# A change to a kernel

A Trainium2 kernel in raw Bass. Each change is traced through the code before it is run; then its result is given, and at the end why.

## The inputs

From the reference program:

~~~python
D_MODEL = 1024
BATCH = 1
SEQ = 1024
DEPTH = 1
DEC_BATCH = 8
DEC_SEQ = 4
PAST_LEN = 4096
PAGE_SIZE = 128
N_MEM = 256
EPS = 1e-6
A_HEADS = 8
A_KV_HEADS = 2
A_GROUP = A_HEADS // A_KV_HEADS
A_HD = 64
WINDOW = 128
A_BLOCK = 128
N_BUCKETS = 32
MAX_DISTANCE = 128
B_HEADS = 4
B_DK = 64
B_DV = 128
B_RANK = 16
B_TAU = 16.0
B_CHUNK = 64
C_HEADS = 4
C_HD = 128
P_HEADS = 8
P_NKEYS = 128
P_DKEY = 256
P_TOPK = 16
P_EXPERTS = P_NKEYS * P_NKEYS
P_BLOCK = 256
A_W = A_HEADS * A_HD
A_KVW = A_KV_HEADS * A_HD
B_KW = B_HEADS * B_DK
B_VW = B_HEADS * B_DV
C_W = C_HEADS * C_HD
N_BRANCH = 3
IN_SIZES = (A_W, A_KVW, A_KVW, B_KW, B_KW, B_VW, B_RANK, B_VW, C_W, N_BRANCH * D_MODEL)
IN_OFFSETS = [int(o) for o in np.cumsum(IN_SIZES)[:-1]]
IN_WIDTH = int(sum(IN_SIZES))
kernel_name = 'hybrid_swa_gla_mem_peer_step'
~~~

The reference program's inputs, by name, type and shape:

~~~text
x_prompt: float32 [1, 1024, 1024]
x_sample: float32 [8, 4, 1024]
mem_prompt: float32 [1, 256, 1024]
cache_win_k: float32 [1, 8, 128, 2, 64]
cache_win_v: float32 [1, 8, 128, 2, 64]
state_gla: float32 [1, 8, 4, 64, 128]
cache_mem_k: float32 [1, 8, 256, 4, 128]
cache_mem_v: float32 [1, 8, 256, 4, 128]
norm1_g: float32 [1, 1024]
w_in: float32 [1, 1024, 5904]
b_gates: float32 [1, 3072]
a_qnorm_g: float32 [1, 64]
a_knorm_g: float32 [1, 64]
a_sinks: float32 [1, 8]
rel_bias: float32 [32, 8]
b_gate_w2: float32 [1, 16, 256]
b_gate_b: float32 [1, 256]
b_gn_g: float32 [1, 128]
c_qnorm_g: float32 [1, 128]
c_knorm_g: float32 [1, 128]
mem_norm_g: float32 [1, 1024]
w_mem_kv: float32 [1, 1024, 1024]
w_br_a: float32 [1, 512, 1024]
w_br_b: float32 [1, 512, 1024]
w_br_c: float32 [1, 512, 1024]
w_out: float32 [1, 1024, 1024]
norm2_g: float32 [1, 1024]
peer_wq: float32 [1, 1024, 2048]
peer_k1: float32 [1, 128, 128]
peer_k2: float32 [1, 128, 128]
peer_u: float32 [1, 16384, 1024]
peer_v: float32 [1, 16384, 1024]
~~~

## The kernel

This version passes the check below. Parts that the changes do not touch are left out, as marked.

~~~python
from contextlib import ExitStack
# ... lines 2 to 7 stand in the diff
AX = mybir.AxisListType.X
P = 128
D = 1024
KT = D // P
TP, NB, TS = 1024, 8, 4
T = TP + NB * TS
NMEM = 256
TM = T + NMEM
CH = T // 3
CHUNKS = [(c * CH, (c + 1) * CH) for c in range(3)]
# ... lines 18 to 20 left out
QA, KA, QB, KB, RB, QC, NF = 0, 4, 5, 7, 9, 13, 17
WIN = 128
WK = WIN + TS
EXT = 384
# ... lines 25 to 31 stand in the diff
        self.eng, self.sem, self.n = eng, sem, count
    def __call__(self, ins):
        ins.then_inc(self.sem, 1)
        self.n += 1
        self.eng.wait_ge(self.sem, self.n)
class Mem:
# ... lines 38 to 43 stand in the diff
        @block.sync
        def _(sp):
            n = 0
            def load(dst, src):
                nonlocal n
                sp.dma_start(dst, src).then_inc(loaded, 16)
# ... lines 50 to 52 left out
            load(m.norm2[:], d["norm2_g"])
            load(m.memg[:], d["mem_norm_g"])
            for half in range(2):
                load(m.qg[64 * half:64 * half + 64, :], d["a_qnorm_g"])
                load(m.kg[64 * half:64 * half + 64, :], d["a_knorm_g"])
# ... lines 58 to 63 left out
            for kv in range(2):
                src = bass.AP(tensor=d["a_sinks"].tensor, offset=4 * kv, ap=[[1, 4], [0, 32], [1, 1]])
# ... lines 66 to 68 left out
            sp.wait_ge(loaded, n)
        @block.vector
        def _(dve):
            dve.memset(m.ones[:], 1.0)
            dve.memset(m.eps[:], EPS)
            dve.memset(m.one[:], 1.0)
def bias_by_distance(nc, m, d, sem):
    with ExitStack() as ctx:
        ext = ctx.enter_context(nc.sbuf_tensor("ext", [8, EXT], F32))
        cleared, picked, ready, out, back = (sem(f"bias_{x}") for x in ("cleared", "picked", "ready", "out", "back"))
        with nc.Block() as block:
            @block.tensor
            def _(pe):
                pe.matmul(m.ps[0:8, 0, 0:WIN], m.relb[:], m.const[0:32, C_HOT:C_HOT + WIN],
                          start=True, stop=True).then_inc(picked, 1)
            @block.vector
            def _(dve):
                dve.memset(ext[:], NEG).then_inc(cleared, 1)
                dve.wait_ge(cleared, 1)
                dve.wait_ge(picked, 1)
                dve.tensor_copy(ext[:, P:P + WIN], m.ps[0:8, 0, 0:WIN]).then_inc(ready, 1)
            @block.sync
            def _(sp):
                sp.wait_ge(ready, 1)
                sp.dma_start(d["skew"], ext[:].unsqueeze(1).broadcast_to([8, P, EXT])).then_inc(out, 16)
                sp.wait_ge(out, 16)
                for h in range(8):
                    src = bass.AP(tensor=d["skew"].tensor, offset=h * P * EXT + P - 1, ap=[[EXT - 1, P], [1, 2 * P]])
                    sp.dma_start(m.bias[:, h // 4, h % 4, :], src).then_inc(back, 16)
                    src = bass.AP(tensor=d["skew"].tensor, offset=h * P * EXT + P - 1,
                                  ap=[[0, NB], [EXT - 1, TS], [1, WK]])
                    g = h % 4
                    sp.dma_start(m.bias_s[32 * g:32 * g + 32, h // 4, :], src).then_inc(back, 16)
                sp.wait_ge(back, 16 * 16)
def norm_features(nc, m, sem, tag, src, dst, parts, loads):
    width = src.shape[2]
    spans = [(a, min(a + CH, width)) for a in range(0, width, CH)]
# ... lines 106 to 124 stand in the diff
                act.wait_ge(summed, KT)
                for b, (a, z) in enumerate(spans):
                    act.activation(root[:, a:z], m.ps[:, b, 0:z - a], ACT.Sqrt, bias=m.eps[:, 0:1],
                                   scale=1.0 / D).then_inc(rooted, 1)
            @block.tensor
            def _(pe):
                for k in range(KT):
                    pe.wait_ge(squared, k + 1)
                    for b, (a, z) in enumerate(spans):
                        mm = pe.matmul(m.ps[:, b, 0:z - a], m.ones[:], sq[:, k % 2, a:z],
                                       start=(k == 0), stop=(k == KT - 1))
                    mm.then_inc(summed, 1)
            @block.vector
            def _(dve):
                dve.wait_ge(rooted, len(spans))
                dve.reciprocal(root[:], root[:]).then_inc(inv, 1)
                dve.wait_ge(inv, 1)
                for k in range(KT):
# ... lines 143 to 148 stand in the diff
        wv = ctx.enter_context(nc.sbuf_tensor("wmv", [P, KT, 512], F32))
        k_loaded, v_loaded, done, kept = (sem(f"mkv_{x}") for x in ("k_loaded", "v_loaded", "done", "kept"))
        with nc.Block() as block:
            @block.sync
            def _(sp):
                sp.dma_start(wk[:], d["w_mk"]).then_inc(k_loaded, 16)
                sp.dma_start(wv[:], d["w_mv"]).then_inc(v_loaded, 16)
            @block.tensor
            def _(pe):
                pe.wait_ge(k_loaded, 16)
                for h in range(4):
                    for k in range(KT):
                        mm = pe.matmul(m.ps[:, h, 0:NMEM], wk[:, h, k, :], m.xn[:, k, T:TM], start=(k == 0),
                                       stop=(k == KT - 1))
                    mm.then_inc(done, 1)
                pe.wait_ge(v_loaded, 16)
# ... lines 165 to 170 left out
            def _(act):
# ... lines 172 to 174 left out
                for c in range(2):
                    act.wait_ge(done, 5 + c)
                    act.copy(m.mv[:, c, :], m.ps[:, 4 + c, :]).then_inc(kept, 1)
                act.wait_ge(kept, 2)
                act.dma_start(d["out_mv"].rearrange("(c n) e -> n c e", c=2), m.mv[:]).then_inc(m.stored, 16)
def project(nc, m, d, sem):
    with ExitStack() as ctx:
# ... lines 182 to 184 left out
        w_loaded = [sem("w_loaded0"), sem("w_loaded1")]
# ... lines 186 to 242 left out
def norm_heads(nc, m, d, sem):
    blk, ones = m.const[:, C_BLK:C_BLK + P], m.ones[:]
# ... lines 245 to 251 left out
        def _(sp):
            sp.dma_start(d["out_wk"], m.f[:, KA, TP - WIN:TP]).then_inc(m.stored, 16)
            sp.dma_start(d["out_mk"], m.mk[:]).then_inc(m.stored, 16)
def norm_units(nc, m, sem, tag, units):
    with ExitStack() as ctx:
        sq = ctx.enter_context(nc.sbuf_tensor(f"{tag}_sq", [P, 4, CH], F32))
        rt = ctx.enter_context(nc.sbuf_tensor(f"{tag}_rt", [P, 4, CH], F32))
        squared, summed, rooted, inverted, scaled = (
            sem(f"{tag}_{x}") for x in ("squared", "summed", "rooted", "inverted", "scaled"))
        with nc.Block() as block:
            @block.scalar
            def _(act):
                for u in range(len(units) + 2):
# ... lines 265 to 270 left out
                    if v >= 0:
# ... lines 272 to 275 left out
                        act.activation(rt[:, v % 4, 0:w], m.ps[:, v % 8, 0:w], ACT.Sqrt, bias=m.eps[:, 0:1],
                                       scale=1.0 / units[v][2]).then_inc(rooted, 1)
            @block.tensor
            def _(pe):
                for u, (x, ones, _, _) in enumerate(units):
                    w = x.shape[1]
                    pe.wait_ge(squared, u + 1)
                    if u >= 8:
                        pe.wait_ge(rooted, u - 7)
                    pe.matmul(m.ps[:, u % 8, 0:w], ones, sq[:, u % 4, 0:w], start=True, stop=True).then_inc(summed, 1)
            @block.vector
            def _(dve):
                for u, (x, _, _, gain) in enumerate(units):
                    w = x.shape[1]
                    dve.wait_ge(rooted, u + 1)
                    dve.reciprocal(rt[:, u % 4, 0:w], rt[:, u % 4, 0:w]).then_inc(inverted, 1)
                    dve.wait_ge(inverted, u + 1)
                    dve.scalar_tensor_tensor(x, x, gain[:, 0:1], rt[:, u % 4, 0:w], ALU.mult,
                                             ALU.mult).then_inc(scaled, 1)
def attend_prompt(nc, m, sem, windowed):
    tag = "win" if windowed else "mem"
    units = [(n, kv) for n in range(BLK) for kv in range(2)] if windowed else [(n, 0) for n in range(BLK)]
    scale = 64 ** -0.5 if windowed else P ** -0.5
    ident = m.const[:, C_ID:C_ID + P]
    with ExitStack() as ctx:
# ... lines 301 to 303 left out
        scored, based, chained, maxed, expd, normed, turned, pt_kept, summed, kept = (
            sem(f"{tag}_{x}") for x in
            ("scored", "based", "chained", "maxed", "expd", "normed", "turned", "pt_kept", "summed", "kept"))
        MAXI, NMAX, SUM, SINK, INV = range(5)
        def lo(n):
            return P if windowed and n == 0 else 0
        with nc.Block() as block:
# ... lines 311 to 354 left out
            def _(dve):
                chain = Chain(dve, chained)
                for u in range(len(units) + 1):
                    if u < len(units):
# ... lines 359 to 361 left out
                        raw = m.ps[:, 2 * (u % 2):2 * (u % 2) + 2, :].rearrange("p b (j k) -> p (b j) k", j=2)[:, :, a:256]
# ... lines 363 to 421 left out
    scale = P ** -0.5
# ... lines 423 to 429 left out
        v_loaded, scored, chained, maxed, expd, normed, turned, pt_kept, summed = (
            sem(f"sm_{x}") for x in
            ("v_loaded", "scored", "chained", "maxed", "expd", "normed", "turned", "pt_kept", "summed"))
# ... lines 433 to 486 left out
            def _(act):
                act.wait_ge(maxed, 1)
                act.activation(s[:], s[:], ACT.Exp, bias=st[:, 1:2], scale=scale, accum_out=st[:, 2:3]).then_inc(expd, 1)
                act.wait_ge(turned, 1)
                act.copy(pt, m.ps[:, 4:8, :].rearrange("p b (i r) -> p (b i) r", i=4)).then_inc(pt_kept, 1)
                act.wait_ge(summed, 2)
                act.copy(m.f[:, QC:QC + 4, TP:T], m.ps[:, 0, 0:P].rearrange("p (h r) -> p h r", h=4))
def attend_window_samples(nc, m, d, sem):
    scale = 64 ** -0.5
# ... lines 496 to 503 left out
        loaded, keys, chained, scored, maxed, expd, normed, turned, pt_kept, summed = (
            sem(f"sw_{x}") for x in
            ("loaded", "keys", "chained", "scored", "maxed", "expd", "normed", "turned", "pt_kept", "summed"))
        with nc.Block() as block:
            @block.sync
            def _(sp):
                sp.dma_start(kk[:, :, 0:WIN], d["win_k"]).then_inc(loaded, 16)
                sp.dma_start(cv[:], d["win_v"].rearrange("b s c -> s b c")).then_inc(loaded, 16)
                sp.wait_ge(loaded, 32)
                sp.wait_ge(keys, 2)
                sp.dma_start(d["out_wks"], kk[:, :, TS:WK]).then_inc(m.stored, 16)
                sp.wait_ge(m.stored, m.stores - 16)
# ... lines 516 to 588 left out
            def _(sp):
                sp.dma_start(scan[:], d["scan"].broadcast_to([P, T])).then_inc(scan_loaded, 16)
            @block.tensor
            def _(pe):
                for j in range(2):
                    for c, (a, e) in enumerate(CHUNKS):
                        pe.matmul(m.ps[:, 3 * j + c, 0:CH], m.w2[:, j * P:j * P + P], m.lr[:, a:e],
                                  start=True, stop=True).then_inc(zed, 1)
# ... lines 597 to 619 left out
        spans = [(0, TP // GC, GC, GC // 2 - 1), (TP, NB, TS, 1)]
# ... lines 621 to 679 left out
        def _(act):
            for t in range(NT):
                r = tile_rows(t)
                act.wait_ge(turned, t + 1)
                act.copy(g.kt[0:r, t, :], m.ps[0:r, t % 8, 0:256]).then_inc(kept, 1)
# ... lines 685 to 791 left out
            def _(sp):
                sp.wait_ge(advanced, 1 + 2 * BLK)
                sp.dma_start(d["out_sp"], state[:, (2 * BLK) % 3]).then_inc(m.stored, 16)
                sp.wait_ge(m.stored, m.stores)
def gla_samples(nc, m, g, d, sem):
    with ExitStack() as ctx:
# ... lines 798 to 800 left out
        loaded, scored, masked, inner, outer, copied, split, updated, advanced, out = (
# ... lines 802 to 876 left out
            def _(act):
                act.wait_ge(inner, 1)
                act.wait_ge(outer, 1)
                for e, dst in enumerate((g.aq, g.kl)):
                    ins = act.copy(dst[:, :, cols], m.ps[:, 2, e * 64:e * 64 + 64].rearrange("p (j t) -> p j t", j=2))
                ins.then_inc(copied, 1)
def finish_gla(nc, m, g, d, sem):
    units = [((g.aq, g.kl)[h % 2][:, h // 2, a:z], m.ones[:], P, m.gng) for h in range(4) for a, z in CHUNKS]
    norm_units(nc, m, sem, "glan", units)
    sig, gated = sem("silu_sigmoid"), sem("silu_gated")
# ... lines 887 to 890 left out
            def _(act):
                for h in range(4):
                    if h >= 2:
                        act.wait_ge(gated, h - 1)
                    act.activation(x[:, h % 2], m.f[:, RB + h, :], ACT.Sigmoid).then_inc(sig, 1)
            @block.vector
            def _(dve):
                for h in range(4):
                    dve.wait_ge(sig, h + 1)
                    r = m.f[:, RB + h, :]
                    chain_in = dve.tensor_tensor(r, r, x[:, h % 2], ALU.mult)
                    chain_in.then_inc(gated, 1)
                    dve.wait_ge(gated, h + 1)
                    dve.tensor_tensor(r, r, (g.aq, g.kl)[h % 2][:, h // 2, :], ALU.mult)
def merge(nc, m, d, sem):
    first = (QA, RB, QC)
    with ExitStack() as ctx:
        w = ctx.enter_context(nc.sbuf_tensor("wm_ring", [P, 2, 36, P], F32))
        sg = ctx.enter_context(nc.sbuf_tensor("merge_sg", [P, 4, CH], F32))
        loaded = [sem("wm_loaded0"), sem("wm_loaded1")]
        done, gated, added, multiplied = (sem(f"merge_{x}") for x in ("done", "gated", "added", "multiplied"))
        units = [(j, c, r) for j in range(KT) for c in range(3) for r in range(3)]
        with nc.Block() as block:
            @block.sync
            def _(sp):
                for j in range(KT):
                    if j >= 2:
                        sp.wait_ge(done, 9 * (j - 1))
                    sp.dma_start(w[:, j % 2], d["w_m"][j]).then_inc(loaded[j % 2], 16)
# ... lines 920 to 937 left out
            def _(act):
                for u, (j, c, r) in enumerate(units):
# ... lines 940 to 944 left out
                    act.activation(sg[:, u % 4], m.ps[:, 2 * (u % 4), 0:CH], ACT.Sigmoid,
                                   bias=m.gates_b[:, j, r:r + 1]).then_inc(gated, 1)
            @block.vector
            def _(dve):
                for u, (j, c, r) in enumerate(units):
# ... lines 950 to 953 left out
                    dve.tensor_tensor(x, sg[:, u % 4], m.ps[:, 2 * (u % 4) + 1, 0:CH], ALU.mult).then_inc(multiplied, 1)
                    dve.wait_ge(multiplied, u + 1)
                    if r:
                        dve.tensor_tensor(dst, dst, x, ALU.add).then_inc(added, 1)
                        dve.wait_ge(added, adds(u))
def project_out(nc, m, d, sem):
    with ExitStack() as ctx:
        w = ctx.enter_context(nc.sbuf_tensor("wo_ring", [P, 2, KT, P], F32))
        x_loaded = sem("wo_x_loaded")
        loaded = [sem("wo_loaded0"), sem("wo_loaded1")]
        done, added = sem("wo_done"), sem("wo_added")
        with nc.Block() as block:
            @block.sync
            def _(sp):
                for n in range(KT):
                    if n >= 2:
                        sp.wait_ge(done, 3 * (n - 1))
                    sp.dma_start(w[:, n % 2], d["w_out"][n]).then_inc(loaded[n % 2], 16)
                    if n == 0:
                        sp.dma_start(m.x2[:], d["x"][:, :, 0:T]).then_inc(x_loaded, 16)
            @block.tensor
            def _(pe):
                for n in range(KT):
                    pe.wait_ge(loaded[n % 2], 16 * (n // 2 + 1))
                    for c, (a, z) in enumerate(CHUNKS):
                        u = 3 * n + c
                        if u >= 8:
                            pe.wait_ge(added, u - 7)
                        for k in range(KT):
                            mm = pe.matmul(m.ps[:, u % 8, 0:CH], w[:, n % 2, k, :], m.h[:, k, a:z], start=(k == 0),
# ... lines 984 to 986 left out
            def _(dve):
                dve.wait_ge(x_loaded, 16)
                for n in range(KT):
                    for c, (a, z) in enumerate(CHUNKS):
                        u = 3 * n + c
                        dve.wait_ge(done, u + 1)
                        dve.tensor_tensor(m.x2[:, n, a:z], m.x2[:, n, a:z], m.ps[:, u % 8, 0:CH], ALU.add).then_inc(added, 1)
def choose_experts(nc, m, d, sem):
    NEGK = -3e38
# ... lines 996 to 1002 stand in the diff
        top = sb("ptop", [P, 2, NT, TOPK])
        idx = sb("pidx", [P, 2, NT, TOPK], U32)
        idf = sb("pidf", [P, 2, NT, TOPK])
        cand = sb("pcand", [P, NT, TOPK, TOPK])
        best = sb("pbest", [P, NT, TOPK])
        expo = sb("pexpo", [P, NT, TOPK])
        pos = sb("ppos", [P, NT, TOPK], U32)
# ... lines 1010 to 1017 stand in the diff
        with nc.Block() as block:
            def exp_gates(act, h):
                act.wait_ge(centred, h + 1)
                act.activation(expo[:], expo[:], ACT.Exp).then_inc(expd, 1)
            def gate_sums(h, dve, step, after):
                step(dve.tensor_reduce(tot[:], expo[:], AX, ALU.add))
                after(0)
                step(dve.reciprocal(tot[:], tot[:]))
                after(0)
                step(dve.tensor_tensor(m.gate[:, :, h * TOPK:h * TOPK + TOPK], expo[:],
                                       tot[:].unsqueeze(2).broadcast_to([P, NT, TOPK]), ALU.mult))
                after(0)
            @block.sync
# ... lines 1031 to 1049 stand in the diff
                    for g in range(3):
                        u = 3 * n + g
                        if u >= 2:
                            pe.wait_ge(sc_kept, u - 1)
                        for t in range(4 * g, min(4 * g + 4, NT)):
                            r = tile_rows(t)
                            mm = pe.matmul(m.ps[0:r, 6 + u % 2, (t % 4) * NK:(t % 4) * NK + NK],
                                           q[:, n % 2, t * P:t * P + r], keys[:, n % 2, :], start=True, stop=True)
                        mm.then_inc(scored, 1)
                queries(0)
                pe.wait_ge(keys_loaded, 16)
                for n in range(2 * HEADS):
# ... lines 1062 to 1069 stand in the diff
                    for g in range(3):
                        u = 3 * n + g
                        act.wait_ge(scored, u + 1)
                        r, k = (P, 4) if g < 2 else (T - TP, 1)
                        act.copy(sc[0:r, n % 2, 4 * g:4 * g + k, :],
                                 m.ps[0:r, 6 + u % 2, 0:k * NK].rearrange("p (t k) -> p t k", k=NK)).then_inc(sc_kept, 1)
                def keep_queries(n):
                    act.wait_ge(projected, n + 1)
                    if n >= 2:
                        act.wait_ge(scored, 3 * (n - 1))
# ... lines 1080 to 1087 stand in the diff
                    if n % 2 and n >= 3:
                        exp_gates(act, n // 2 - 1)
                exp_gates(act, HEADS - 1)
# ... lines 1091 to 1156 left out
def build_gate_matrix(nc, m, d, sem):
    with ExitStack() as ctx:
        def sb(name, shape, dt=F32):
            return ctx.enter_context(nc.sbuf_tensor(name, shape, dt))
# ... lines 1161 to 1166 left out
        stored = [sem("gm_stored0"), sem("gm_stored1")]
# ... lines 1168 to 1171 left out
            def _(pe):
                for s in range(3):
                    for t in range(NT):
                        r, u = tile_rows(t), s * NT + t
                        if u >= 8:
                            pe.wait_ge(t_kept, u - 7)
                        pe.transpose(m.ps[:, u % 8, 0:r], srcs[s][0:r, t, :],
                                     m.const[0:r, C_ID:C_ID + r]).then_inc(turned, 1)
            @block.scalar
            def _(act):
                for s in range(3):
                    for t in range(NT):
                        r, u = tile_rows(t), s * NT + t
                        act.wait_ge(turned, u + 1)
                        act.copy(turned_in[:, s, t * P:t * P + r], m.ps[:, u % 8, 0:r]).then_inc(t_kept, 1)
        GROUPS = TBG // 4
        with nc.Block() as block:
            @block.vector
            def _(dve):
                def group(g, first, q):
# ... lines 1192 to 1206 left out
            def _(pe):
                def group(g, first, q):
                    pe.wait_ge(made, g + 1)
                    if not first:
                        pe.wait_ge(copied, g - 1)
                    for i in range(4):
                        mm = pe.matmul(m.ps[:, q, i * P:i * P + P], hot[:, 4 * q + i, :], wgt[:, 4 * q + i, :],
                                       start=True, stop=True)
                    mm.then_inc(used, 1)
                group(0, True, 0)
                group(1, True, 1)
                with pe.Fori(1, T // 8) as i:
                    group(2 * i, False, 0)
                    group(2 * i + 1, False, 1)
            @block.scalar
            def _(act):
                for blk in range(T // TBG):
                    if blk >= 2:
                        act.wait_ge(stored[blk % 2], 16 * (blk // 2))
                    with act.Fori(0, GROUPS // 2) as i:
                        for q in range(2):
                            g = 2 * i + q
                            act.wait_ge(used, g + (blk * GROUPS + 1))
                            act.copy(out[:, blk % 2, :, bass.ds(4 * g, 4)].rearrange("p n t -> p t n"),
                                     m.ps[:, q, :].rearrange("p (t n) -> p t n", t=4)).then_inc(copied, 1)
            @block.sync
# ... lines 1233 to 1345 stand in the diff
        @block.sync
        def _(sp):
            sp.dma_start(d["out_y"], m.x2[:]).then_inc(out, 16)
            sp.wait_ge(out, 16)
            sp.wait_ge(m.stored, m.stores)
def build(nc, d, until=99):
    with ExitStack() as ctx:
        m = Mem()
        signals, handles = ExitStack(), []
        def sem(name):
            handles.append(signals.enter_context(nc.semaphore(name)))
            return handles[-1]
# ... lines 1358 to 1360 left out
                def _(sp):
                    for x in handles:
                        sp.sem_clear(x)
            signals.close()
            handles.clear()
        def sb(stack, name, shape, dt=F32):
            return stack.enter_context(nc.sbuf_tensor(name, shape, dt))
        m.ps = ctx.enter_context(nc.psum_tensor("ps", [P, 8, 512], F32))
        m.const, m.ones = sb(ctx, "const", [P, C_END]), sb(ctx, "ones", [P, P])
        m.norm2 = sb(ctx, "norm2", [P, KT])
        m.eps, m.one = sb(ctx, "eps", [P, 1]), sb(ctx, "one", [P, 1])
        m.xn = sb(ctx, "xn", [P, KT, TM])
        m.x2 = m.xn[:, :, 0:T]
        m.stored = ctx.enter_context(nc.semaphore("stored"))
        m.stores = 16 * (1 + 1 + NB + 1 + 2 + 1 + 1)
        with ExitStack() as mix:
# ... lines 1377 to 1384 left out
            norm_features(nc, m, sem, "n1", m.xn, m.xn, [(0, T, m.norm1), (T, TM, m.memg)], d["x"])
# ... lines 1386 to 1398 left out
                    m.bias = sb(window, "bias", [P, 2, 4, 256])
# ... lines 1400 to 1416 left out
            merge(nc, m, d, sem)
            project_out(nc, m, d, sem)
        clear_semaphores()
# ... lines 1420 to 1427 stand in the diff
                if until == 9:
                    return m
                build_gate_matrix(nc, m, d, sem)
# ... lines 1431 to 1456 left out
def lay_out(x):
# ... lines 1458 to 1477 left out
    gates = gl.reshape(KT, P, 3, KT, P).transpose(3, 1, 2, 0, 4).reshape(KT, P, 24, P)
# ... lines 1479 to 1482 left out
    a["w_q"] = c(tiles(x["peer_wq"][0]))
# ... lines 1484 to 1500 left out
    a["const"], a["scan"] = constants()
    return a
OUTS = {
# ... lines 1504 to 1510 stand in the diff
    t.update({name: nc.dram_tensor(name, shape, F32).ap() for name, shape in SCRATCH.items()})
    return t
def kernel(**inputs):
# ... lines 1514 to 1520 left out
    y = np.asarray(r["out_y"]).transpose(2, 1, 0).reshape(T, D)
# ... lines 1522 to 1534 left out
~~~

## The check

Each version is built for the chip and then run in the instruction-level simulator with its race detector on. The run must end, and the outputs must be finite and agree with the reference within bounds. A version can fail by a data race, a semaphore race, a deadlock, NaN or inf, wrong values, a read of memory that it has not written, or a refusal by the build. The simulator fills memory that was never written with NaN and refuses most reads of bytes that still belong to an earlier tile. The race detector takes semaphore waits and drains, with what follows from them, as order. Queue order serves between TensorE's matmuls and transposes, except in the row-tile case below; on another engine it does not order a compute instruction's write after an earlier compute instruction's read, whatever the distance. It also counts as data races, when nothing orders them, two engines on one PSUM bank and 32-partition quadrant, reads included; two matmuls from different row tiles of one tiling mode into one bank and quadrant; and two Pool instructions in which different Q7 cores both read or both write the same 16 partitions, the cores being counted from each operand's start partition. A wait on an engine's compute instruction covers its earlier compute instructions. Most reads of SBUF or PSUM bytes last written under another tensor's name are refused, padding included.

## Change 1, to the kernel above

~~~diff
--- before.py
+++ after.py
@@ -2,6 +2,7 @@
 import concourse.bass as bass
 from concourse import mybir
 F32 = mybir.dt.float32
+F32R = mybir.dt.float32r
 U32 = mybir.dt.uint32
 ALU = mybir.AluOpType
 ACT = mybir.ActivationFunctionType
@@ -25,7 +26,7 @@
 GC = 64
 HEADS, TOPK, NK = 8, 16, 128
 NT = BLK + 1
-TBG = 88
+TBG = 48
 C_ID, C_BLK, C_IOTA, C_TRI, C_TRIS, C_OWN, C_SEL, C_HOT, C_END = 0, 128, 256, 384, 448, 480, 488, 496, 624
 class Chain:
     def __init__(self, eng, sem, count=0):
@@ -38,6 +39,10 @@
     pass
 def tile_rows(t):
     return P if t < BLK else T - TP
+def exact_product(pe, out, w, x, first, last):
+    pe.matmul(out, w[0], x[0], start=first, stop=False)
+    pe.matmul(out, w[0], x[1], start=False, stop=False)
+    return pe.matmul(out, w[1], x[0], start=False, stop=last)
 def load_small(nc, m, d, sem):
     loaded = sem("small_loaded")
     with nc.Block() as block:
@@ -106,19 +111,17 @@
     with ExitStack() as ctx:
         sq = ctx.enter_context(nc.sbuf_tensor(f"{tag}_sq", [P, 2, width], F32))
         root = ctx.enter_context(nc.sbuf_tensor(f"{tag}_root", [P, width], F32))
-        x_loaded = [sem(f"{tag}_loaded{k}") for k in range(KT)] if loads else None
+        x_loaded = [sem(f"{tag}_loaded{k}") for k in range(KT)]
         squared, summed, rooted, inv = (sem(f"{tag}_{x}") for x in ("squared", "summed", "rooted", "inverted"))
         with nc.Block() as block:
             @block.sync
             def _(sp):
-                if loads:
-                    for k in range(KT):
-                        sp.dma_start(src[:, k, :], loads[:, k, :]).then_inc(x_loaded[k], 16)
+                for k in range(KT):
+                    sp.dma_start(src[:, k, :], loads[:, k, :]).then_inc(x_loaded[k], 16)
             @block.scalar
             def _(act):
                 for k in range(KT):
-                    if loads:
-                        act.wait_ge(x_loaded[k], 16)
+                    act.wait_ge(x_loaded[k], 16)
                     if k >= 2:
                         act.wait_ge(summed, k - 1)
                     act.activation(sq[:, k % 2, :], src[:, k, :], ACT.Square).then_inc(squared, 1)
@@ -143,6 +146,52 @@
                     for a, z, gain in parts:
                         dve.scalar_tensor_tensor(dst[:, k, a:z], src[:, k, a:z], gain[:, k:k + 1], root[:, a:z],
                                                  ALU.mult, ALU.mult)
+def norm_and_split(nc, m, sem):
+    spans = [(a, min(a + CH, T)) for a in range(0, T, CH)]
+    with ExitStack() as ctx:
+        sq = ctx.enter_context(nc.sbuf_tensor("n2_sq", [P, 2, T], F32))
+        full = ctx.enter_context(nc.sbuf_tensor("n2_full", [P, 2, T], F32))
+        root = ctx.enter_context(nc.sbuf_tensor("n2_root", [P, T], F32))
+        squared, summed, rooted, inv, scaled, high, low = (
+            sem(f"n2_{x}") for x in ("squared", "summed", "rooted", "inverted", "scaled", "high", "low"))
+        with nc.Block() as block:
+            @block.scalar
+            def _(act):
+                for k in range(KT):
+                    if k >= 2:
+                        act.wait_ge(summed, k - 1)
+                    act.activation(sq[:, k % 2, :], m.x2[:, k, :], ACT.Square).then_inc(squared, 1)
+                act.wait_ge(summed, KT)
+                for b, (a, z) in enumerate(spans):
+                    act.activation(root[:, a:z], m.ps[:, b, 0:z - a], ACT.Sqrt, bias=m.eps[:, 0:1],
+                                   scale=1.0 / D).then_inc(rooted, 1)
+                for k in range(KT):
+                    act.wait_ge(scaled, k + 1)
+                    act.copy(m.hn[0][:, k, :], full[:, k % 2, :]).then_inc(high, 1)
+            @block.tensor
+            def _(pe):
+                for k in range(KT):
+                    pe.wait_ge(squared, k + 1)
+                    for b, (a, z) in enumerate(spans):
+                        mm = pe.matmul(m.ps[:, b, 0:z - a], m.ones[:], sq[:, k % 2, a:z],
+                                       start=(k == 0), stop=(k == KT - 1))
+                    mm.then_inc(summed, 1)
+            @block.vector
+            def _(dve):
+                for b, (a, z) in enumerate(spans):
+                    dve.wait_ge(rooted, b + 1)
+                    dve.reciprocal(root[:, a:z], root[:, a:z]).then_inc(inv, 1)
+                dve.wait_ge(inv, len(spans))
+                for k in range(KT + 1):
+                    if k < KT:
+                        if k >= 2:
+                            dve.wait_ge(low, k - 1)
+                        dve.scalar_tensor_tensor(full[:, k % 2, :], m.x2[:, k, :], m.norm2[:, k:k + 1], root[:],
+                                                 ALU.mult, ALU.mult).then_inc(scaled, 1)
+                    if k:
+                        dve.wait_ge(high, k)
+                        dve.tensor_tensor(m.hn[1][:, k - 1, :], full[:, (k - 1) % 2, :],
+                                          m.hn[0][:, k - 1, :].bitcast(F32), ALU.subtract).then_inc(low, 1)
 def project_memory(nc, m, d, sem):
     with ExitStack() as ctx:
         wk = ctx.enter_context(nc.sbuf_tensor("wmk", [P, 4, KT, P], F32))
@@ -996,7 +1045,8 @@
     with ExitStack() as ctx:
         def sb(name, shape, dt=F32):
             return ctx.enter_context(nc.sbuf_tensor(name, shape, dt))
-        w = sb("wq_ring", [P, 2, KT, P])
+        raw = sb("wq_raw", [P, KT, P])
+        w = (sb("wq_high", [P, 2, KT, P], F32R), sb("wq_low", [P, 2, KT, P], F32R))
         keys = sb("keys", [P, 2, NK])
         q = sb("pq", [P, 2, T])
         sc = sb("psc", [P, 2, NT, NK])
@@ -1010,8 +1060,7 @@
         half = sb("phalf", [P, 2, NT, TOPK], U32)
         halff = sb("phalff", [P, 2, NT, TOPK])
         tot = sb("ptot", [P, NT])
-        w_loaded = [sem("wq_loaded0"), sem("wq_loaded1")]
-        keys_loaded = sem("pk_loaded")
+        w_loaded, w_high, w_low, keys_loaded = (sem(f"wq_{x}") for x in ("loaded", "high", "low", "keys_loaded"))
         projected, q_kept, scored, sc_kept, sc_used, seq, centred, expd = (
             sem(f"peer_{x}") for x in
             ("projected", "q_kept", "scored", "sc_kept", "sc_used", "seq", "centred", "expd"))
@@ -1031,19 +1080,19 @@
             def _(sp):
                 sp.dma_start(keys[:], d["keys"]).then_inc(keys_loaded, 16)
                 for n in range(2 * HEADS):
-                    if n >= 2:
-                        sp.wait_ge(projected, n - 1)
-                    sp.dma_start(w[:, n % 2], d["w_q"][n]).then_inc(w_loaded[n % 2], 16)
+                    if n:
+                        sp.wait_ge(w_low, n)
+                    sp.dma_start(raw[:], d["w_q"][n]).then_inc(w_loaded, 16)
             @block.tensor
             def _(pe):
                 def queries(n):
-                    pe.wait_ge(w_loaded[n % 2], 16 * (n // 2 + 1))
+                    pe.wait_ge(w_low, n + 1)
                     if n >= 2:
                         pe.wait_ge(q_kept, n - 1)
                     for c, (a, z) in enumerate(CHUNKS):
                         for k in range(KT):
-                            mm = pe.matmul(m.ps[:, 3 * (n % 2) + c, 0:CH], w[:, n % 2, k, :], m.hn[:, k, a:z],
-                                           start=(k == 0), stop=(k == KT - 1))
+                            mm = exact_product(pe, m.ps[:, 3 * (n % 2) + c, 0:CH], [x[:, n % 2, k, :] for x in w],
+                                               [x[:, k, a:z] for x in m.hn], k == 0, k == KT - 1)
                     mm.then_inc(projected, 1)
                 def scores(n):
                     pe.wait_ge(q_kept, n + 1)
@@ -1062,8 +1111,19 @@
                     if n + 1 < 2 * HEADS:
                         queries(n + 1)
                     scores(n)
+            @block.gpsimd
+            def _(pool):
+                for n in range(2 * HEADS):
+                    pool.wait_ge(w_high, n + 1)
+                    pool.tensor_tensor(w[1][:, n % 2], raw[:], w[0][:, n % 2].bitcast(F32), ALU.subtract).then_inc(w_low, 1)
             @block.scalar
             def _(act):
+                def round_weights(n):
+                    if n < 2 * HEADS:
+                        act.wait_ge(w_loaded, 16 * (n + 1))
+                        if n >= 2:
+                            act.wait_ge(projected, n - 1)
+                        act.copy(w[0][:, n % 2], raw[:]).then_inc(w_high, 1)
                 def keep_scores(n):
                     if n >= 2:
                         act.wait_ge(sc_used, n - 1)
@@ -1080,8 +1140,11 @@
                     ins = act.copy(q[:, n % 2, :].rearrange("p (c t) -> p c t", c=3),
                                    m.ps[:, 3 * (n % 2):3 * (n % 2) + 3, 0:CH])
                     ins.then_inc(q_kept, 1)
+                round_weights(0)
+                round_weights(1)
                 keep_queries(0)
                 for n in range(2 * HEADS):
+                    round_weights(n + 2)
                     if n + 1 < 2 * HEADS:
                         keep_queries(n + 1)
                     keep_scores(n)
@@ -1233,113 +1296,181 @@
             def _(sp):
                 for blk in range(T // TBG):
                     sp.wait_ge(copied, GROUPS * (blk + 1))
-                    sp.dma_start(d["gates"][:, :, blk * TBG:blk * TBG + TBG].rearrange("n p t -> p n t"),
-                                 out[:, blk % 2]).then_inc(stored[blk % 2], 16)
+                    sp.dma_start(d["gates"][blk], out[:, blk % 2]).then_inc(stored[blk % 2], 16)
                 for i in range(2):
                     sp.wait_ge(stored[i], 16 * (T // TBG // 2))
 def run_experts(nc, m, d, sem):
     GR = 2
+    LAST = NK // GR - 1
     with ExitStack() as ctx:
         def sb(name, shape, dt=F32):
             return ctx.enter_context(nc.sbuf_tensor(name, shape, dt))
-        ut = sb("x_u", [P, 2, KT, P])
-        vt = sb("x_v", [P, 2, GR, D])
-        gt = sb("x_g", [P, 2, T])
-        hid = sb("x_h", [P, 2, GR, T])
-        u_loaded, v_loaded, g_loaded = ([sem(f"x_{w}_loaded{i}") for i in range(2)] for w in "uvg")
-        hidden, gelu_done, gated, multiplied, added = (
-            sem(f"x_{x}") for x in ("hidden", "gelu", "gated", "multiplied", "added"))
+        u_raw = sb("x_u", [P, KT, P])
+        u = (sb("x_u_high", [P, GR, KT, P], F32R), sb("x_u_low", [P, GR, KT, P], F32R))
+        v_raw = [m.xn[:, 4 * i:4 * i + 4, T:TM] for i in range(GR)]
+        v = (sb("x_v_high", [P, GR, D], F32R), sb("x_v_low", [P, GR, D], F32R))
+        gates = sb("x_g", [P, T // TBG, GR, TBG])
+        act = sb("x_act", [P, GR, T])
+        split = (sb("x_act_high", [P, 2, GR, T], F32R), sb("x_act_low", [P, 2, GR, T], F32R))
+        u_loaded, g_loaded = sem("x_u_loaded"), sem("x_g_loaded")
+        v_loaded = [sem(f"x_v_loaded{i}") for i in range(GR)]
+        hidden, gelu_done, gated, act_high, act_low, u_high, u_low, v_high, v_low, multiplied, added = (
+            sem(f"x_{x}") for x in ("hidden", "gelu", "gated", "act_high", "act_low", "u_high", "u_low", "v_high",
+                                    "v_low", "multiplied", "added"))
+        def all_groups(eng, group):
+            group(0, 0, True, False, False)
+            group(1, 1, False, True, False)
+            with eng.Fori(1, LAST // 2) as i:
+                group(2 * i, 0, False, False, False)
+                group(2 * i + 1, 1, False, False, False)
+            group(LAST - 1, 0, False, False, False)
+            group(LAST, 1, False, False, True)
         with nc.Block() as block:
             @block.sync
             def _(sp):
-                def group(g, p, first, second):
+                def load_v(n, i, early):
+                    if not early:
+                        sp.wait_ge(v_low, n - 1)
+                    sp.dma_start(v_raw[i], d["v"][bass.ds(n, 1)].rearrange("o p (k e) -> p (o k) e", k=4)).then_inc(v_loaded[i], 16)
+                def group(g, p, first, second, last):
                     for i in range(GR):
                         n = g * GR + i
-                        if not first:
-                            sp.wait_ge(hidden, 3 * (n - 1))
-                        sp.dma_start(ut[:, i], d["u"][bass.ds(n, 1)].rearrange("o p k n -> p (o k) n")).then_inc(u_loaded[i], 16)
-                        if not first:
-                            sp.wait_ge(gated, n - 1)
-                        sp.dma_start(gt[:, i], d["gates"][bass.ds(n, 1)].rearrange("o p t -> p (o t)")).then_inc(g_loaded[i], 16)
-                    if not (first or second):
-                        sp.wait_ge(multiplied, 24 * (g - 1))
-                    sp.dma_start(vt[:, p], d["v"][bass.ds(g * GR, GR)].rearrange("i p e -> p i e")).then_inc(v_loaded[p], 16)
-                group(0, 0, True, False)
-                group(1, 1, False, True)
-                with sp.Fori(1, NK // GR // 2) as i:
-                    group(2 * i, 0, False, False)
-                    group(2 * i + 1, 1, False, False)
-            @block.tensor
-            def _(pe):
-                def hidden_products(g, p, first):
+                        if not (first and i == 0):
+                            sp.wait_ge(u_low, n)
+                        sp.dma_start(u_raw[:], d["u"][bass.ds(n, 1)].rearrange("o p k n -> p (o k) n")).then_inc(u_loaded, 16)
+                        if i == 0:
+                            if not first:
+                                sp.wait_ge(gated, GR * g)
+                            src = bass.AP(tensor=d["gates"].tensor, offset=g * (GR * TBG),
+                                          ap=[[NK * TBG, P], [NK * NK * TBG, T // TBG], [1, GR * TBG]])
+                            sp.dma_start(gates[:].rearrange("p b i t -> p b (i t)"), src).then_inc(g_loaded, 16)
+                        if not (first and i == 0):
+                            load_v(n - 1, 1 - i, first or (second and i == 0))
+                all_groups(sp, group)
+                load_v(NK - 1, 1, False)
+            @block.tensor
+            def _(pe):
+                def hidden_products(g, first):
                     for i in range(GR):
                         n = g * GR + i
-                        pe.wait_ge(u_loaded[i], 16 * (g + 1))
+                        pe.wait_ge(u_low, n + 1)
                         if not first:
                             pe.wait_ge(gelu_done, 3 * (n - 1))
                         for c, (a, z) in enumerate(CHUNKS):
                             for k in range(KT):
-                                mm = pe.matmul(m.ps[:, 3 * i + c, 0:CH], ut[:, i, k, :], m.hn[:, k, a:z],
-                                               start=(k == 0), stop=(k == KT - 1))
+                                mm = exact_product(pe, m.ps[:, 3 * i + c, 0:CH], [x[:, i, k, :] for x in u],
+                                                   [x[:, k, a:z] for x in m.hn], k == 0, k == KT - 1)
                             mm.then_inc(hidden, 1)
-                def output_products(g, p, half, first):
-                    pe.wait_ge(v_loaded[p], 16 * (half + 1))
-                    pe.wait_ge(gated, GR * g + GR)
-                    for u in range(24):
-                        j, c = u // 3, u % 3
+                def output_products(g, p, first):
+                    pe.wait_ge(v_low, GR * g + GR)
+                    pe.wait_ge(act_low, GR * g + GR)
+                    for x in range(24):
+                        j, c = x // 3, x % 3
                         a, z = CHUNKS[c]
-                        if not (first and u < 2):
-                            pe.wait_ge(added, 24 * g + u - 1)
+                        if not (first and x < 2):
+                            pe.wait_ge(added, 24 * g + x - 1)
                         for i in range(GR):
-                            mm = pe.matmul(m.ps[:, 6 + u % 2, 0:CH], vt[:, p, i, j * P:j * P + P], hid[:, p, i, a:z],
-                                           start=(i == 0), stop=(i == GR - 1))
+                            mm = exact_product(pe, m.ps[:, 6 + x % 2, 0:CH], [y[:, i, j * P:j * P + P] for y in v],
+                                               [y[:, p, i, a:z] for y in split], i == 0, i == GR - 1)
                         mm.then_inc(multiplied, 1)
-                hidden_products(0, 0, True)
-                hidden_products(1, 1, False)
-                output_products(0, 0, 0, True)
+                hidden_products(0, True)
+                hidden_products(1, False)
+                output_products(0, 0, True)
                 with pe.Fori(1, NK // GR // 2) as i:
-                    hidden_products(2 * i, 0, False)
-                    output_products(2 * i - 1, 1, i - 1, False)
-                    hidden_products(2 * i + 1, 1, False)
-                    output_products(2 * i, 0, i, False)
-                last = NK // GR - 1
-                output_products(last, 1, last // 2, False)
-            @block.scalar
-            def _(act):
-                def group(g, p, early):
-                    for i in range(GR):
-                        n = g * GR + i
-                        if not early:
-                            act.wait_ge(multiplied, 24 * (g - 1))
-                        for c, (a, z) in enumerate(CHUNKS):
-                            act.wait_ge(hidden, 3 * n + c + 1)
-                            act.activation(hid[:, p, i, a:z], m.ps[:, 3 * i + c, 0:CH], ACT.Gelu).then_inc(gelu_done, 1)
-                group(0, 0, True)
-                group(1, 1, True)
-                with act.Fori(1, NK // GR // 2) as i:
-                    group(2 * i, 0, False)
-                    group(2 * i + 1, 1, False)
+                    hidden_products(2 * i, False)
+                    output_products(2 * i - 1, 1, False)
+                    hidden_products(2 * i + 1, False)
+                    output_products(2 * i, 0, False)
+                output_products(LAST, 1, False)
+            @block.scalar
+            def _(sc):
+                def round_u(n, i, first=False):
+                    sc.wait_ge(u_loaded, 16 * (n + 1))
+                    if not first:
+                        sc.wait_ge(hidden, 3 * (n - 1))
+                    sc.copy(u[0][:, i], u_raw[:]).then_inc(u_high, 1)
+                def round_act(g, p, i, early):
+                    sc.wait_ge(gated, GR * g + i + 1)
+                    if not early:
+                        sc.wait_ge(multiplied, 24 * (g - 1))
+                    sc.copy(split[0][:, p, i], act[:, i]).then_inc(act_high, 1)
+                def round_v(g, i, first):
+                    sc.wait_ge(v_loaded[i], 16 * (g + 1))
+                    if not first:
+                        sc.wait_ge(multiplied, 24 * g)
+                    sc.copy(v[0][:, i].rearrange("p (k e) -> p k e", k=4), v_raw[i]).then_inc(v_high, 1)
+                def gelu(n, i, first):
+                    if not first:
+                        sc.wait_ge(act_low, n - 1)
+                    for c, (a, z) in enumerate(CHUNKS):
+                        sc.wait_ge(hidden, 3 * n + c + 1)
+                        sc.activation(act[:, i, a:z], m.ps[:, 3 * i + c, 0:CH], ACT.Gelu).then_inc(gelu_done, 1)
+                def group(g, p, first, second, last):
+                    n = GR * g
+                    round_u(n + 1, 1, first)
+                    if not first:
+                        round_act(g - 1, 1 - p, 1, second)
+                        round_v(g - 1, 0, second)
+                    gelu(n, 0, first)
+                    if not last:
+                        round_u(n + 2, 0)
+                    round_act(g, p, 0, first or second)
+                    if not first:
+                        round_v(g - 1, 1, second)
+                    gelu(n + 1, 1, first)
+                round_u(0, 0, True)
+                all_groups(sc, group)
+                round_act(LAST, LAST % 2, 1, False)
+                for i in range(GR):
+                    round_v(LAST, i, False)
             @block.gpsimd
             def _(pool):
-                def group(g, p):
+                def group(g):
+                    pool.wait_ge(g_loaded, 16 * (g + 1))
                     for i in range(GR):
-                        n = g * GR + i
-                        pool.wait_ge(g_loaded[i], 16 * (g + 1))
-                        pool.wait_ge(gelu_done, 3 * n + 3)
-                        pool.tensor_tensor(hid[:, p, i, :], hid[:, p, i, :], gt[:, i, :], ALU.mult).then_inc(gated, 1)
-                with pool.Fori(0, NK // GR // 2) as i:
-                    group(2 * i, 0)
-                    group(2 * i + 1, 1)
+                        pool.wait_ge(gelu_done, 3 * (g * GR + i) + 3)
+                        x = act[:, i].rearrange("p (b t) -> p b t", t=TBG)
+                        pool.tensor_tensor(x, x, gates[:, :, i], ALU.mult).then_inc(gated, 1)
+                with pool.Fori(0, NK // GR) as g:
+                    group(g)
             @block.vector
             def _(dve):
-                def group(g):
-                    for u in range(24):
-                        j, c = u // 3, u % 3
+                def rest_u(n, i):
+                    dve.wait_ge(u_high, n + 1)
+                    dve.tensor_tensor(u[1][:, i], u_raw[:], u[0][:, i].bitcast(F32), ALU.subtract).then_inc(u_low, 1)
+                def rest_act(g, p, i):
+                    dve.wait_ge(act_high, GR * g + i + 1)
+                    dve.tensor_tensor(split[1][:, p, i], act[:, i], split[0][:, p, i].bitcast(F32),
+                                      ALU.subtract).then_inc(act_low, 1)
+                def rest_v(g, i):
+                    dve.wait_ge(v_high, GR * g + i + 1)
+                    dve.tensor_tensor(v[1][:, i].rearrange("p (k e) -> p k e", k=4), v_raw[i],
+                                      v[0][:, i].bitcast(F32).rearrange("p (k e) -> p k e", k=4),
+                                      ALU.subtract).then_inc(v_low, 1)
+                def add_outputs(g):
+                    for x in range(24):
+                        j, c = x // 3, x % 3
                         a, z = CHUNKS[c]
-                        dve.wait_ge(multiplied, 24 * g + u + 1)
-                        dve.tensor_tensor(m.x2[:, j, a:z], m.x2[:, j, a:z], m.ps[:, 6 + u % 2, 0:CH], ALU.add).then_inc(added, 1)
-                with dve.Fori(0, NK // GR) as g:
-                    group(g)
+                        dve.wait_ge(multiplied, 24 * g + x + 1)
+                        dve.tensor_tensor(m.x2[:, j, a:z], m.x2[:, j, a:z], m.ps[:, 6 + x % 2, 0:CH], ALU.add).then_inc(added, 1)
+                def group(g, p, first, second, last):
+                    n = GR * g
+                    rest_u(n + 1, 1)
+                    if not first:
+                        rest_act(g - 1, 1 - p, 1)
+                        rest_v(g - 1, 0)
+                    if not last:
+                        rest_u(n + 2, 0)
+                    rest_act(g, p, 0)
+                    if not first:
+                        rest_v(g - 1, 1)
+                        add_outputs(g - 1)
+                rest_u(0, 0)
+                all_groups(dve, group)
+                rest_act(LAST, LAST % 2, 1)
+                for i in range(GR):
+                    rest_v(LAST, i)
+                add_outputs(LAST)
 def store_output(nc, m, d, sem):
     out = sem("y_stored")
     with nc.Block() as block:
@@ -1420,8 +1551,8 @@
         if until == 7:
             return m
         with ExitStack() as peer:
-            m.hn = sb(peer, "hn", [P, KT, T])
-            norm_features(nc, m, sem, "n2", m.x2, m.hn, [(0, T, m.norm2)], None)
+            m.hn = (sb(peer, "hn_high", [P, KT, T], F32R), sb(peer, "hn_low", [P, KT, T], F32R))
+            norm_and_split(nc, m, sem)
             with ExitStack() as chosen:
                 m.e1, m.e2, m.gate = (sb(chosen, x, [P, NT, HEADS * TOPK]) for x in ("e1", "e2", "gate"))
                 choose_experts(nc, m, d, sem)
@@ -1504,7 +1635,7 @@
     "out_y": (P, KT, T), "out_wk": (P, WIN), "out_wv": (WIN, P), "out_sp": (P, 2, P), "out_mk": (P, 4, NMEM),
     "out_mv": (NMEM, 512), "out_wks": (P, NB, WIN), "out_wvs": (NB, WIN, P), "out_ss": (NB, 4, 64, P),
 }
-SCRATCH = {"skew": (8, P, EXT), "gates": (NK, NK, T)}
+SCRATCH = {"skew": (8, P, EXT), "gates": (T // TBG, NK, NK, TBG)}
 def declare(nc, arrays):
     t = {name: nc.dram_tensor(f"in_{name}", x.shape, F32, kind="ExternalInput").ap() for name, x in arrays.items()}
     t.update({name: nc.dram_tensor(name, shape, F32, kind="ExternalOutput").ap() for name, shape in OUTS.items()})
~~~

### Trace

1. Hunks in order.
 - F32R is added; TBG goes from 88 to 48.
 - `exact_product` issues three matmuls per product.
 - `norm_features` always loads.
 - New `norm_and_split`: sq, full, root, PSUM banks 0-2, seven semaphores, writes `m.hn[0]` and `m.hn[1]`.
 - `choose_experts`: one `raw` tile, `w` high/low rings, and a Pool stage.
 - Gate scratch becomes (22, 128, 128, 48) and is stored per block.
 - `run_experts` is rewritten: raw u and v tiles (v in `m.xn[..., T:TM]`), high/low splits, one gates tile, new waits.
 - `m.hn` becomes a tuple.

2. Space. T=1056, TM=1312. Base: xn 41984, hn 2×33792=67584, const, ones and small tiles about 3040, together 112608. Experts: u_raw 4096, u 16384, v 16384, gates 22·2·48·4=8448, act 8448, split 33792; 87552. The total is 200160 of about 212992. Choosing: printed tiles about 55.9 KB plus e1/e2/gate 13824, total about 182 KB. In the gate matrix `out` should shrink with TBG (its line is left out). Room is sufficient.

3. TBG=48. 1056/48=22 blocks, an even number, and GROUPS=12, so `Fori(0, 6)` covers 12 groups per block. 22·12=264 groups equals PE's 2+131·2=264. The final wait is `16 * (T // TBG // 2)`=176, and each `stored` gets 11 stores. Block 2 waits for 16, one store. These agree.

4. Is the gate layout still right? Earlier, out[p,n,t] went to gates[n,p,t]. Now `d["gates"][blk]` is [p][n][t]. The reader uses partition step 128·48, block step 128·128·48, offset g·96 and a run of 96, which is n=2g,2g+1 by 48 tokens. The tile [P,22,2,48] merges to [P,22,96]. Pool reads `gates[:, :, i]` as [P,22,48] against act viewed (b t). Token order matches.

5. `norm_and_split`. Can `full[:, k%2]` be overwritten early? At k=2 DVE waits low≥1, so the k=0 subtract is finished; it had waited high≥1, so the ScalarE read is finished as well. ScalarE waits scaled≥k+1 before its copy. `dve.wait_ge(inv, len(spans))` orders the reciprocals before root is read. Banks 0-2 are read by ScalarE only after summed≥8. At k=8 only the last subtract runs. No gap.

6. `norm_features` without the `if loads`: the printed call passes `d["x"]`; the n2 call is gone.

7. `choose_experts`. SP load n waits `w_low` ≥ n: Pool's subtract n-1 is complete and contains w_high n. `round_weights(n)` waits projected≥n-1, so queries(n-2) has left both halves of slot n%2. Pool writes `w[1]` only after w_high n+1, which carries that same PE wait. Pool's older read of `w[0]` slot n%2 is covered because w_loaded 16(n+1) follows w_low n. PE waits w_low≥n+1. Deadlock? ScalarE rounds 0 and 1 (SP needs w_low 1, Pool supplies it), then at trip n rounds n+2, requiring projected n+1, which keep_queries(n) had already required. For n=14 and 15 the rounding is skipped. It advances.

8. Operands. Pool touches only SBUF. F32R operands are written by copies or subtractions with F32R output and read back as F32 of the same width. Matmul outputs are fp32, N=352, within a bank. Does accumulation survive three products? start falls only on the first, stop only on the last. The dropped low·low term is second order. The Trainium skill does not give the float32r mantissa.

9. `all_groups`: LAST=63; groups 0, 1, Fori(1,31) gives 2..61, then 62 and 63. PE: hidden 0, 1, output 0, then Fori(1,32) hidden to 63, output to 62, then output 63. Counts agree.

10. u path. SP reload n waits u_low≥n. `round_u(n)` waits hidden≥3(n-1), meaning n-2 is done and the slot is free; n=2 waits 3. DVE's u_low write follows u_high. PE waits u_low n+1. Closed by these waits.

11. act path. gelu(n) waits act_low≥n-1: item n-2's residual is finished, which implies its high copy and Pool's multiply. `round_act(g)` waits multiplied≥24(g-1), so output(g-2) has released split slot p; g=0,1 need none. In group 2, round_act(1,1,1) has early False and waits for 0, harmless. PSUM: hidden n waits gelu_done≥3(n-1), freeing banks 3i..3i+2. Banks 6 and 7: x=0 of group 1 waits added≥23, which frees x=22's bank 6.

12. v path. Does the raw v in `m.xn` overlap x2? x2 is columns 0:1056, v_raw columns 1056:1312: disjoint. load_v(2,0) waits v_low≥1 (rest_v(0,0)); load_v(3,1) waits 2; load_v(127,1) waits 126. `round_v(g)` waits multiplied≥24g, so output(g-1) has finished with the single v pair. The [P,4,256] views match 1024 elements.

13. Gates: reload g waits gated≥2g, and Pool waits 16(g+1). Only one load is in flight.

14. Could the crossed orders lock? Group 1: ScalarE round_u(3) needs SP past gated≥2, reached after gelu(1). round_v(0,0) uses load_v(0,0) from group 0. round_u(4) needs u_loaded 80; before that SP passes v_low≥1, supplied by DVE's rest_v(0,0), and u_low≥4, supplied by rest_u(3); hidden≥9 comes from PE n=2, needing gelu_done 3. gelu(3) needs act_low 2, earlier in DVE order. Then DVE's add_outputs(0) needs PE output(0) with v_low 2 and act_low 2, both already given. Group 2: round_v(1,0) waits multiplied≥24, met by add_outputs(0), which needs nothing from ScalarE's group 2. SP's load_v(4,0) waits v_low 3, ScalarE and DVE having reached it. Later groups repeat this shift.

15. Tail: DVE's group 63 ends in add_outputs(62), so multiplied reaches 24·63 for round_v(63,i); rest_v gives v_low 128; output(63) and add_outputs(63) finish. Act, u and v counters rise in the same order on ScalarE and DVE.

16. Weighing. No fault follows from the printed lines. The riskiest access is the single-buffered v pair, overwritten behind PE's output products; `sc.wait_ge(multiplied, 24 * g)` closes it. What remains is builder acceptance: the register-valued AP offset and F32R output on Pool. The forecast is a pass.

Verdict before the run: it passes the check (chance of passing: 83 in 100).

### Result

The version passed the check.

## Why change 1 passed

A near version deadlocked:

~~~text
DeadlockException: Deadlock detected!
simulate(): machine quiescent with 18 timeline(s) still parked — deadlock:
  core 0 I-11429: parked on SemWait { wait: SyncWait { sync_type: semaphore, id: 217, ant_name: Some("x_v_low"), wait_mode: sem_ge_imm, wait_value: Some(1), wait_reg: None }, receive_overhead_ns: 0 }
  core 0 I-11744: parked on SemWait { wait: SyncWait { sync_type: semaphore, id: 219, ant_name: Some("x_u_low"), wait_mode: sem_ge_imm, wait_value: Some(4), wait_reg: None }, receive_overhead_ns: 12 }
[cut]
~~~

From that version to this one:

~~~diff
--- before.py
+++ after.py
@@ -1329,4 +1329,8 @@
             @block.sync
             def _(sp):
+                def load_v(n, i, early):
+                    if not early:
+                        sp.wait_ge(v_low, n - 1)
+                    sp.dma_start(v_raw[i], d["v"][bass.ds(n, 1)].rearrange("o p (k e) -> p (o k) e", k=4)).then_inc(v_loaded[i], 16)
                 def group(g, p, first, second, last):
                     for i in range(GR):
@@ -1341,8 +1345,8 @@
                                           ap=[[NK * TBG, P], [NK * NK * TBG, T // TBG], [1, GR * TBG]])
                             sp.dma_start(gates[:].rearrange("p b i t -> p b (i t)"), src).then_inc(g_loaded, 16)
-                        if not first:
-                            sp.wait_ge(v_low, n - 1)
-                        sp.dma_start(v_raw[i], d["v"][bass.ds(n, 1)].rearrange("o p (k e) -> p (o k) e", k=4)).then_inc(v_loaded[i], 16)
+                        if not (first and i == 0):
+                            load_v(n - 1, 1 - i, first or (second and i == 0))
                 all_groups(sp, group)
+                load_v(NK - 1, 1, False)
             @block.tensor
             def _(pe):
~~~

The place most easily broken is the SP queue in `run_experts`, which carries u, gates and v loads in one order. In the near version SP at n=2 ran `sp.wait_ge(v_low, n - 1)`, a wait for 1, before it could issue u load 3. But v_low 1 comes from `rest_v(0, 0)`, which DVE reaches in group 1 only after `rest_u(3, 1)`. That needs u_high 4, and so ScalarE's `round_u(3, 1)` and u_loaded 64, which is u load 3. The cycle is closed. The message shows a wait for x_v_low 1, likely SP's, and a wait for x_u_low 4, likely PE's before hidden product 3.

Now `load_v(n - 1, 1 - i, first or (second and i == 0))` follows the u load of item n. At n=2 it loads v 1 with no wait. At n=3 u load 3 is issued first, and only then does `load_v(2, 0, False)` wait for v_low 1. ScalarE and DVE can therefore pass u 3 and reach v 0. The last v is loaded after `all_groups`.

The rule comes from the code: a queue must not wait for an increment that depends on a load standing later in that same queue.

On a chip. No chip run of this version is shown, and a pass in the simulator leaves that open.

The trace in hindsight. The forecast was right. Step 14 decided it: it lets `round_u(3)` depend only on "SP past gated≥2", then follows v_low 1, u_low 4 and hidden 9 round to their suppliers.

Step 14 is false where it says "multiplied≥24, met by add_outputs(0)". The 24 increments come from PE's `output_products(0, 0, True)` through `mm.then_inc(multiplied, 1)`; `add_outputs` increments `added`. PE needs `added` from DVE to go on, so the conclusion stands.

The pass settles the doubts of step 16: the builder took the register-valued offset and the F32R output on Pool. Step 2's size of `out` in the gate matrix rested on a left-out line.

To carry over. When one DMA queue feeds several single-buffered streams whose consumers also run in a fixed order, check for each wait on that queue that the awaited increment needs no load issued later on it, starting with the first group that waits.
